# A change to a kernel

A Trainium2 kernel in raw Bass. Each change is traced through the code before it is run; then its result is given, and at the end why.

## The inputs

From the reference program:

~~~python
D_MODEL = 1024
BATCH = 1
SEQ = 1024
DEPTH = 1
PLE_DIM = 256
GDN_HEADS = 4
GDN_HEAD_DIM = 128
GDN_WIDTH = GDN_HEADS * GDN_HEAD_DIM
GDN_CONV = 4
GDN_CHUNK = 64
SB_HEADS = 8
SB_HEAD_DIM = 64
SB_WIDTH = SB_HEADS * SB_HEAD_DIM
SB_BLOCK = 128
D_MIX = GDN_WIDTH + SB_WIDTH
IN_COLS = 4 * GDN_WIDTH + 2 * GDN_HEADS + 3 * SB_WIDTH
N_GROUPS = 8
EXPERTS_PER_GROUP = 8
N_EXPERTS = N_GROUPS * EXPERTS_PER_GROUP
TOP_K = 2
D_EXPERT = D_MODEL // 4
MOE_BLOCK = 128
EPS = 1e-6
kernel_name = 'hybrid_gdn_stickbreak_hmoe_block'
_drawn_inputs = setup_inputs
def setup_inputs(seed: int = 0) -> dict:
    key = jax.random.key(seed)
    ks = jax.random.split(key, 22)
    f32 = jnp.float32
    def normal(k, shape, scale):
        return jax.random.normal(k, shape, f32) * scale
    def gain(k, shape):
        return 1.0 + 0.02 * jax.random.normal(k, shape, f32)
    return {
        'x': normal(ks[0], (BATCH, SEQ, D_MODEL), 1.0),
        'p': normal(ks[1], (DEPTH, BATCH, SEQ, PLE_DIM), 1.0),
        'ln_mix': gain(ks[2], (DEPTH, D_MODEL)),
        'w_in': normal(ks[3], (DEPTH, D_MODEL, IN_COLS), D_MODEL ** -0.5),
        'conv_w': normal(ks[4], (DEPTH, GDN_CONV, 3 * GDN_WIDTH), GDN_CONV ** -0.5),
        'a_log': jnp.log(jax.random.uniform(ks[5], (DEPTH, GDN_HEADS), f32, 1.0, 16.0)),
        'dt_bias': normal(ks[6], (DEPTH, GDN_HEADS), 0.1),
        'gdn_norm_w': gain(ks[7], (DEPTH, GDN_HEAD_DIM)),
        'sb_norm_w': gain(ks[8], (DEPTH, SB_HEAD_DIM)),
        'w_out': normal(ks[9], (DEPTH, D_MIX, D_MODEL), D_MIX ** -0.5),
        'ln_moe': gain(ks[10], (DEPTH, D_MODEL)),
        'w_router_group': normal(ks[11], (DEPTH, D_MODEL, N_GROUPS), D_MODEL ** -0.5),
        'b_router_group': normal(ks[12], (DEPTH, N_GROUPS), 0.01),
        'w_router_expert': normal(ks[13], (DEPTH, D_MODEL, N_EXPERTS), D_MODEL ** -0.5),
        'b_router_expert': normal(ks[14], (DEPTH, N_EXPERTS), 0.01),
        'w_expert_gate': normal(ks[15], (DEPTH, N_EXPERTS, D_MODEL, D_EXPERT), D_MODEL ** -0.5),
        'w_expert_up': normal(ks[16], (DEPTH, N_EXPERTS, D_MODEL, D_EXPERT), D_MODEL ** -0.5),
        'w_expert_down': normal(ks[17], (DEPTH, N_EXPERTS, D_EXPERT, D_MODEL), D_EXPERT ** -0.5),
        'ln_ple': gain(ks[18], (DEPTH, D_MODEL)),
        'w_ple_gate': normal(ks[19], (DEPTH, D_MODEL, D_MODEL), D_MODEL ** -0.5),
        'w_ple_proj': normal(ks[20], (DEPTH, PLE_DIM, D_MODEL), PLE_DIM ** -0.5),
        'ln_final': gain(ks[21], (D_MODEL,)),
    }
def setup_inputs(seed=0):
    import zlib
    import numpy as np
    out = dict(_drawn_inputs(seed))
    spreads = {}
    factors = {'a_log': 5.089,
     'dt_bias': 8.0,
     'gdn_norm_w': 5.471,
     'sb_norm_w': 3.176,
     'ln_moe': 3.077,
     'b_router_group': 6.598,
     'b_router_expert': 6.183,
     'ln_ple': 8.0,
     'ln_final': 2.748}
    for name, (base, spread) in spreads.items():
        noise = np.random.default_rng([zlib.crc32(name.encode()), seed]).standard_normal(out[name].shape)
        drawn = base * np.exp(spread * noise) if base else spread * noise
        out[name] = jnp.asarray(drawn.astype(out[name].dtype))
    for name, factor in factors.items():
        out[name] = (out[name] * factor).astype(out[name].dtype)
    return out
~~~

## The kernel

This version passes the check below. Parts that the changes do not touch are left out, as marked.

~~~python
import numpy as np
import concourse.bass as bass
from concourse import mybir
from contextlib import ExitStack
F32 = mybir.dt.float32
BF16 = mybir.dt.bfloat16
I32 = mybir.dt.int32
U32 = mybir.dt.uint32
ALU = mybir.AluOpType
ACT = mybir.ActivationFunctionType
AX = mybir.AxisListType
ds = bass.ds
P = 128
SEQ, D = 1024, 1024
NT = SEQ // P
KT = D // P
GH, GD, CONV = 4, 128, 4
GW = GH * GD
SH, SD = 8, 64
SW = SH * SD
# ... lines 21 to 25 left out
NQK = 2 * GH
NQKV = 3 * GH
NSQK = 2 * SW // P
# ... lines 29 to 35 stand in the diff
    consts = {
# ... lines 37 to 55 stand in the diff
    NCT = NQKV + NSQK
    NZ = GW + 2 * GH
    ZH = NZ // 2
    rows_v = rows_d.rearrange("(n t h) p -> t n (h p)", n=3, t=NT)
    with ExitStack() as ctx:
        sb = lambda n, s, d=F32: ctx.enter_context(nc.sbuf_tensor(n, s, d))
        pb = lambda n, s, d=F32: ctx.enter_context(nc.psum_tensor(n, s, d))
        sems = []
        def sem(n):
            sems.append(nc.alloc_semaphore(n))
            return sems[-1]
# ... lines 67 to 69 left out
        u_sb = sb("u_sb", [P, 2, CONV - 1 + SEQ])
        cacc = sb("cacc", [P, SEQ])
# ... lines 72 to 86 left out
        g = sb("g_dec", [P, TH])
        dl = sb("dl", [P, TH])
        egc = sb("egc", [P, TH])
        rt = sb("rt", [P, NT, NQK])
# ... lines 91 to 101 stand in the diff
        ps_gate = pb("ps_gate", [P, 512])
        pst = [ps[1][:].rearrange("p (k n) -> p k n", k=KT), psk[:].rearrange("p a (k n) -> p (a k) n", n=P)]
        ps_taps = ps_small[:, 0:CONV * NQKV]
        psn = ps_small[:, 64:64 + NT * NQK].rearrange("p (t c) -> p t c", t=NT)
        p_cum = ps_gate[:, 0:2 * TH].rearrange("p (a i) -> p a i", a=2)
# ... lines 107 to 111 left out
        y_stored = [sem("y_stored_even"), sem("y_stored_odd")]
        ch_done, ch_copied, conv_done, conv_step, silu_done, sqr_done, ssq_done = (sem(n) for n in (
            "ch_done", "ch_copied", "conv_done", "conv_step", "silu_done", "sqr_done", "ssq_done"))
        wz_in, wv_in, ones_done, pad_done, tok_done, tok_read, z_stored = (sem(n) for n in (
            "wz_in", "wv_in", "ones_done", "pad_done", "tok_done", "tok_read", "z_stored"))
        hp_in, upto_in, v_step, a_step, pe_cum, rows_tr, rows_ok, rows_st = (sem(n) for n in (
            "hp_in", "upto_in", "v_step", "a_step", "pe_cum", "rows_tr", "rows_ok", "rows_st"))
# ... lines 119 to 124 stand in the diff
            def _(sp):
                def load_w(ct):
# ... lines 127 to 132 stand in the diff
                        sp.dma_start(ident[:], A["c_ident"]).then_inc(const_in, 16)
                        sp.dma_start(lnw[:], A["ln_mix"][0].rearrange("(p k) -> p k", k=KT)).then_inc(const_in, 16)
# ... lines 135 to 139 left out
                sp.dma_start(hp[:, 0, :], A["a_log"][0:1, :].to_broadcast([P, GH])).then_inc(hp_in, 16)
                sp.dma_start(hp[:, 1, :], A["dt_bias"][0:1, :].to_broadcast([P, GH])).then_inc(hp_in, 16)
                sp.dma_start(upto[:], A["c_upto"]).then_inc(upto_in, 16)
                for ct in range(NCT):
# ... lines 144 to 146 left out
                    if ct == NQK:
                        sp.wait_ge(tok_done, 2 * NT)
                        sp.dma_start(w_tok[:, :, 0:SW], w_v[:, :, C_SV:C_SV + SW]).then_inc(wv_in, 16)
                        sp.wait_ge(tok_read, 2 * NT)
                        sp.dma_start(S["z_d"].rearrange("(t p) n -> p t n", p=P), z_sb).then_inc(z_stored, 16)
                    if ct < NQKV:
                        sp.wait_ge(silu_done, ct + 1)
                        sp.dma_start(qkv_d[ct * P:(ct + 1) * P, :], y_sb[:, ct % 2]).then_inc(y_stored[ct % 2], 16)
                    else:
                        sp.wait_ge(ch_copied, ct + 1)
                        sp.dma_start(sqk_d[(ct - NQKV) * P:(ct - NQKV + 1) * P, :], y_sb[:, ct % 2]).then_inc(y_stored[ct % 2], 16)
                    if ct == NQK + 2:
                        sp.wait_ge(rows_ok, 1)
                        sp.dma_start(rows_d, rows_sb[:]).then_inc(rows_st, 16)
# ... lines 161 to 173 stand in the diff
                def transposes(t):
                    pe.wait_ge(xn_done, t + 1)
# ... lines 176 to 197 left out
                def token_rows(m, t, bank, c0, n):
                    if m >= 2:
                        pe.wait_ge(tok_read, m - 1)
                    for k in range(KT):
# ... lines 202 to 207 stand in the diff
                    transposes(t)
                project(0, 0)
# ... lines 210 to 223 left out
                for ct in range(NQK, NCT):
# ... lines 225 to 230 left out
                        pe.matmul(p_cum[:, 1, :], ones[:], g[:], start=True, stop=True).then_inc(pe_cum, 1)
                    if ct == NQK + 2:
# ... lines 233 to 238 stand in the diff
            @block.scalar
            def _(act):
# ... lines 241 to 247 left out
                def conv_and_silu(ct):
# ... lines 249 to 252 left out
                    act.activation(u_sb[:, s, CONV - 1:], ps[s][:], ACT.Copy).then_inc(ch_copied, 1)
                    act.wait_ge(conv_done, ct + 1)
                    if ct >= 2:
                        act.wait_ge(y_stored[s], 16 * (ct // 2))
                    act.activation(y_sb[:, s], cacc[:], ACT.Silu).then_inc(silu_done, 1)
# ... lines 258 to 263 left out
                for t in range(NT):
                    act.wait_ge(tok_done, 2 * t + 1)
                    act.activation(z_sb[:, t, 0:ZH], psk[:, 0, 0:ZH], ACT.Silu).then_inc(tok_read, 1)
                    act.wait_ge(tok_done, 2 * t + 2)
                    act.activation(z_sb[:, t, ZH:GW], psk[:, 1, 0:GW - ZH], ACT.Silu)
                    act.activation(ba_sb[:, t, :], psk[:, 1, GW - ZH:ZH], ACT.Copy).then_inc(tok_read, 1)
# ... lines 270 to 275 left out
                act.wait_ge(tok_read, 2 * NT)
# ... lines 277 to 280 left out
                conv_and_silu(NQK + 1)
# ... lines 282 to 284 left out
                act.activation(col_last[:], p_cum[:, 1, :], ACT.Exp).then_inc(a_step, 1)
# ... lines 286 to 303 stand in the diff
            @block.vector
            def _(dve):
                dve.memset(ones[:], 1.0).then_inc(ones_done, 1)
                for s in range(2):
                    dve.memset(u_sb[:, s, 0:CONV - 1], 0.0).then_inc(pad_done, 1)
# ... lines 309 to 311 left out
                for t in range(NT + 1):
# ... lines 313 to 317 left out
                    if t >= 1:
                        dve.wait_ge(tr_done, t)
                        dve.tensor_tensor(hT[:, :, (t - 1) * P:t * P], pst[(t - 1) % 2],
                                          lnw[:].unsqueeze(2).to_broadcast([P, KT, P]), ALU.mult).then_inc(hT_done, 1)
                def convolve(ct):
# ... lines 323 to 326 left out
                    dve.tensor_scalar(cacc[:], u_sb[:, s, CONV - 1:], taps[:, CONV - 1, ct:ct + 1], None, ALU.mult).then_inc(conv_step, 1)
                    for i in range(CONV - 1):
                        dve.wait_ge(conv_step, ct * (CONV - 1) + i + 1)
                        dve.scalar_tensor_tensor(cacc[:], u_sb[:, s, i:i + SEQ], taps[:, i, ct:ct + 1], cacc[:],
                                                 ALU.mult, ALU.add).then_inc(conv_step if i < CONV - 2 else conv_done, 1)
# ... lines 332 to 341 left out
                dve.wait_ge(tok_read, 2 * NT)
# ... lines 343 to 346 left out
                dve.wait_ge(ssq_done, NQK)
# ... lines 348 to 371 left out
                convolve(NQK + 2)
# ... lines 373 to 378 stand in the diff
                    row = lambda n: row_b[:, s, n, :].rearrange("p (h i) -> p h i", h=GH)
                    b3 = lambda v: v[:, hs].unsqueeze(2).to_broadcast([P, GH, P])
                    dve.wait_ge(row_in[s], 16 * (c // 2 + 1))
                    if c >= 2:
                        dve.wait_ge(mat_done, c - 1)
                    dve.tensor_tensor(dec[:, s], row(0), b3(cols[:, 0, :]), ALU.subtract).then_inc(diff_step, 1)
# ... lines 385 to 387 left out
                    dve.tensor_tensor(dec[:, s], dec[:, s], b3(r_k), ALU.mult).then_inc(dk_done, 1)
# ... lines 389 to 394 stand in the diff
                pool.wait_ge(nh_done, 1)
                for t in range(NT):
                    pool.wait_ge(ss_done, t + 1)
                    pool.tensor_scalar(rsx[:, t:t + 1], ssx[:, t:t + 1], 1.0 / D, EPS, ALU.mult, ALU.add).then_inc(ms_done, 1)
                    pool.wait_ge(ms_done, t + 1)
                    pool.tensor_tensor(rsx[:, t:t + 1], rsx[:, t:t + 1], neghalf[:], ALU.pow).then_inc(rs_done, 1)
                for c in range(NT):
                    s = c % 2
                    hs = slice(c * GH, (c + 1) * GH)
                    pool.wait_ge(egr_done, c + 1)
                    pool.wait_ge(row_in[s], 16 * (c // 2 + 1))
                    pool.tensor_tensor(row_q[:, hs], egr[:, s], row_b[:, s, 1, :].rearrange("p (h i) -> p h i", h=GH), ALU.mult).then_inc(rq_done, 1)
                    pool.wait_ge(mat_done, c + 1)
# ... lines 408 to 414 stand in the diff
NS = len(STRIPS)
def stage_mixers(nc, A, S):
# ... lines 417 to 423 stand in the diff
    with ExitStack() as ctx:
        sb = lambda n, s, d=F32: ctx.enter_context(nc.sbuf_tensor(n, s, d))
# ... lines 426 to 432 stand in the diff
        qk_st = sb("qk_st", [SD, 2, 2, SEQ])
        rem = sb("rem", [P, 2, 512])
        brk = sb("brk", [P, 2, 512])
        Pm = sb("Pm", [P, 2, SEQ + 1])
# ... lines 437 to 443 left out
        chunk_in = [sem("chunk_in0"), sem("chunk_in1")]
        head_in = [sem("head_in0"), sem("head_in1")]
        setup = sem("m_setup")
# ... lines 447 to 462 stand in the diff
            with e.Fori(0, NT // 2) as j:
                for s in range(2):
                    body(j, s, 2 * j + s)
        with nc.Block() as block:
            @block.sync
            def _(sp):
                def load(i, s):
                    sp.dma_start(gst[:, s], qkv_v[:, :, ds(i * P, P)]).then_inc(chunk_in[s], 16)
                    sp.dma_start(qk_st[:, s], sqk_v[:, :, ds(i, 1), :].rearrange("p a h t -> p a (h t)")).then_inc(head_in[s], 16)
                sp.dma_start(masks[:], A["c_masks"]).then_inc(mask_in, 16)
                load(0, 0)
                load(1, 1)
                with sp.Fori(0, NT // 2 - 1) as j:
                    for s in range(2):
                        i = 2 * j + s
                        sp.wait_ge(S_ok, i + 2)
                        sp.wait_ge(log_done, i * NS + NS)
                        sp.sem_inc(passed, 1)
                        sp.wait_ge(qe_ok, i + 1)
                        sp.sem_inc(passed, 1)
                        load(i + 2, s)
            @block.tensor
            def _(pe):
                hd = lambda x, h: x[:, h, :]
                def logits(i, s, j, k):
                    t, c0, c1 = STRIPS[k]
# ... lines 489 to 497 left out
                def transposes(i, k):
                    t, c0, c1 = STRIPS[k]
# ... lines 500 to 504 left out
                def weighted(i, k):
                    t, c0, c1 = STRIPS[k]
# ... lines 507 to 509 left out
                    first = c1 == (t + 1) * P
                    n = (c1 - c0) // P
                    for b in range(n):
                        last = pe.matmul(OB[:, t, :], wT[:, k % 2, b * P:(b + 1) * P], v_sb[:, c0 // P + b, ds(i * SD, SD)],
                                         start=first and b == 0, stop=c0 == 0 and b == n - 1)
# ... lines 515 to 526 stand in the diff
                        last.then_inc(qk_done, 1)
                    elif piece == "vt_kt":
# ... lines 529 to 559 stand in the diff
                            last = pe.matmul(GA[:, h, :], hd(k, h), St[:, h, :], start=True, stop=True)
# ... lines 561 to 567 stand in the diff
                    elif piece == "ods":
                        pe.wait_ge(qe_ok, i + 1)
                        pe.wait_ge(VN_ok, i + 1)
                        for h in range(GH):
                            pe.matmul(GB[:, h, :], qe[:, h, :], St[:, h, :], start=True, stop=False)
                            last = pe.matmul(GB[:, h, :], QKT[:, h, :], VN[:, h, :], start=False, stop=True)
                        last.then_inc(o_done, 1)
                        for h in range(GH):
                            last = pe.matmul(GA[:, h, :], kd[:, h, :], VN[:, h, :], start=True, stop=True)
                        last.then_inc(ds_done, 1)
                pe.wait_ge(setup, 3)
                pe.wait_ge(pool_step, 4)
# ... lines 580 to 585 stand in the diff
                            logits(i, s, j, k)
# ... lines 587 to 596 left out
            def _(act):
                flat = lambda x: x[:].rearrange("p h n -> p (h n)")
                def breaks(i, k):
                    t, c0, c1 = STRIPS[k]
# ... lines 601 to 605 left out
                def evacuate(i, k):
                    t, c0, c1 = STRIPS[k]
# ... lines 608 to 610 left out
                    act.activation(wT[:, k % 2, 0:n], TB[k % 2][:, 0:n], ACT.Copy).then_inc(ev_done, 1)
                def delta(piece, i):
# ... lines 613 to 621 stand in the diff
                    elif piece == "ods":
                        act.wait_ge(o_done, i + 1)
                        act.activation(mx[:, ds(i, 1), 0:GW].rearrange("p a n -> p (a n)"), flat(GB), ACT.Copy).then_inc(O_ok, 1)
                act.sem_inc(sig_done, 2)
                act.sem_inc(ev_done, 2)
                act.sem_inc(at_done, 1)
                act.sem_inc(O_ok, 1)
                def body(j, s, i):
# ... lines 630 to 639 left out
                    act.activation(mx[:, :, ds(i * SD + GW, SD)], OB[:], ACT.Copy).then_inc(at_done, 1)
                both(body, act)
            @block.vector
            def _(dve):
                dve.memset(St[:], 0.0).then_inc(setup, 1)
                for n in range(2):
                    dve.memset(Pm[:, n, SEQ:SEQ + 1], 1.0).then_inc(setup, 1)
                dve.wait_ge(setup, 3)
                dve.sem_inc(S_ok, 1)
                dve.wait_ge(mask_in, 16)
                def scan(i, k):
                    t, c0, c1 = STRIPS[k]
# ... lines 652 to 656 left out
                    out = Pm[:, t % 2, o + c0:o + c1]
                    dve.tensor_tensor_scan(out[:, ::-1], rem[:, k % 2, 0:n][:, ::-1], rem[:, k % 2, 0:n][:, ::-1],
                                           Pm[:, t % 2, o + c1:o + c1 + 1], ALU.mult, ALU.bypass).then_inc(scan_done, 1)
# ... lines 660 to 668 stand in the diff
                        dve.wait_ge(vt_done, i + 1)
# ... lines 670 to 693 stand in the diff
                        dve.wait_ge(ks_done, i + 1)
                        for h in range(GH):
                            last = dve.scalar_tensor_tensor(R[:, h, :], GA[:, h, :], coef[:, ds(i * GH + h, 1)], vb[:, h, :], ALU.mult, ALU.add)
                        last.then_inc(R_ok, 1)
                    elif piece == "ods":
                        dve.wait_ge(ds_done, i + 2)
                        dve.wait_ge(Sg_ok, i + 1)
                        dve.tensor_tensor(St[:], Sg[:], GA[:], ALU.add).then_inc(S_ok, 1)
# ... lines 702 to 709 left out
                both(body, dve)
            @block.gpsimd
            def _(pool):
                pool.sem_inc(w_done, 2)
                pool.memset(negb[:], 0.0).then_inc(pool_step, 1)
                pool.memset(identb[:], 0.0).then_inc(pool_step, 1)
                pool.wait_ge(pool_step, 2)
                pool.affine_select(out=negb[:], in_=negb[:], compare_op=ALU.is_gt, fill=-1e30, base=0,
# ... lines 718 to 724 stand in the diff
                    o = SEQ - (t + 1) * P
                    pool.wait_ge(scan_done, i * NS + (k + 1))
                    pool.wait_ge(tr_done, i * NS + (k + 1))
                    pool.tensor_tensor(wt[:, k % 3, 0:n], brk[:, k % 2, 0:n], Pm[:, t % 2, o + c0 + 1:o + c1 + 1],
                                       ALU.mult).then_inc(w_done, 1)
# ... lines 730 to 740 stand in the diff
                        weights(i, k)
# ... lines 742 to 750 left out
def stage_output_projection(nc, A, S):
    ident, mx, lg_sb = (S[n] for n in ("ident", "mx", "lg_sb"))
# ... lines 753 to 756 left out
    with ExitStack() as ctx:
        sb = lambda n, s, d=F32: ctx.enter_context(nc.sbuf_tensor(n, s, d))
        pb = lambda n, s, d=F32: ctx.enter_context(nc.psum_tensor(n, s, d))
        sem = lambda n: ctx.enter_context(nc.semaphore(n))
# ... lines 761 to 786 left out
        passed = sem("o_passed")
        h_out = [sem("h_out0"), sem("h_out1")]
        with nc.Block() as block:
            @block.sync
            def _(sp):
                def load_rows(t, s):
                    sp.dma_start(x_sb[:, s], x_v[:, ds(t, 1), :].rearrange("p a d -> p (a d)")).then_inc(x_in[s], 16)
                    sp.dma_start(z_sb[:, s], z_v[:, ds(t, 1), :].rearrange("p a n -> p (a n)")).then_inc(z_in[s], 16)
# ... lines 795 to 806 left out
                sp.dma_start(b_r[:, 0:NG], A["b_router_group"][0:1, :].to_broadcast([P, NG])).then_inc(small_in, 16)
                sp.dma_start(b_r[:, NG:NR], A["b_router_expert"][0:1, :].to_broadcast([P, NE])).then_inc(small_in, 16)
# ... lines 809 to 981 left out
def stage_route(nc, A, S):
    lg, gates, onehot, rank, npass = (S[n] for n in ("lg_sb", "gates", "onehot", "rank", "npass"))
    with ExitStack() as ctx:
        sb = lambda n, s, d=F32: ctx.enter_context(nc.sbuf_tensor(n, s, d))
        pb = lambda n, s, d=F32: ctx.enter_context(nc.psum_tensor(n, s, d))
        sem = lambda n: ctx.enter_context(nc.semaphore(n))
# ... lines 988 to 996 left out
        before = sb("before", [P, P], BF16)
# ... lines 998 to 1002 left out
        with nc.Block() as block:
            @block.gpsimd
            def _(pool):
# ... lines 1006 to 1010 left out
                pool.affine_select(out=before[:], in_=before[:], compare_op=ALU.is_gt, fill=0.0, base=0,
                                   pattern=[[1, P]], channel_multiplier=-1).then_inc(g_ok, 1)
# ... lines 1013 to 1088 left out
def stage_experts(nc, A, S):
    onehot, rank, npass, ident = S["onehot"], S["rank"], S["npass"], S["ident"]
    h_d, y_d, w_gu, gu_in = S["h_d"], S["y_d"], S["w_gu"], S["gu_in"]
# ... lines 1092 to 1094 left out
    with ExitStack() as ctx:
        sb = lambda n, s, d=F32: ctx.enter_context(nc.sbuf_tensor(n, s, d))
        pb = lambda n, s, d=F32: ctx.enter_context(nc.psum_tensor(n, s, d))
        sem = lambda n: ctx.enter_context(nc.semaphore(n))
# ... lines 1099 to 1111 left out
        hs = sb("hs", [P, DE])
# ... lines 1113 to 1124 left out
        passed = sem("e_passed")
        hot_ok, tab_pe, tab_step, tab_ok = sem("hot_ok"), sem("tab_pe"), sem("tab_step"), sem("tab_ok")
        xt_done, xT_ok, gu_done, sg_ok, hs_ok, ht_done, hT_ok, y_done, ys_ok = (sem(n) for n in (
# ... lines 1128 to 1351 left out
def stage_per_layer_embedding(nc, A, S):
    ident, x_sb, gates, w_g = (S[n] for n in ("ident", "mx", "gates", "w_g"))
# ... lines 1354 to 1357 left out
    with ExitStack() as ctx:
        sb = lambda n, s, d=F32: ctx.enter_context(nc.sbuf_tensor(n, s, d))
        pb = lambda n, s, d=F32: ctx.enter_context(nc.psum_tensor(n, s, d))
        sem = lambda n: ctx.enter_context(nc.semaphore(n))
# ... lines 1362 to 1377 left out
        passed = sem("f_passed")
# ... lines 1379 to 1381 left out
        x2_step, x2_ok, s2_ok, r2_step, r2_ok, xn_ok, xt_done, xT_ok = (sem(n) for n in (
# ... lines 1383 to 1386 left out
        with nc.Block() as block:
# ... lines 1388 to 1462 left out
            def _(dve):
                def combine(t, s, nth):
# ... lines 1465 to 1469 left out
                    if not (isinstance(t, int) and t < 2):
                        dve.wait_ge(xt_done, t - 1)
                    dve.tensor_scalar(xn[:, s], xrow(t), ss[:, s, 0:1], None, ALU.mult).then_inc(xn_ok, 1)
                def embed(t, s):
# ... lines 1474 to 1477 left out
                    dve.tensor_tensor(xrow(t), xrow(t), gt[:], ALU.add).then_inc(x3_ok, 1)
# ... lines 1479 to 1497 left out
            def _(pe):
                def transposes(t, s, first, nth):
# ... lines 1500 to 1510 left out
                    last.then_inc(xt_done, 1)
# ... lines 1512 to 1537 left out
                tiles_skewed(pe, step)
# ... lines 1539 to 1545 stand in the diff
        keep(whole, "ident", [P, P])
        keep(whole, "mx", [P, NT, D])
        with ExitStack() as mixing:
            keep(mixing, "v_sb", [P, NT, SW])
            for name in ("decay_qk", "decay_kk", "row_q"):
                keep(mixing, name, [P, TH, P])
# ... lines 1552 to 1559 stand in the diff
        S["w_g"] = S["w_gu"][:, 0].rearrange("p (k n) -> p k n", k=KT)
        S["gu_in"] = [whole.enter_context(nc.semaphore(f"gu_in{s}")) for s in range(2)]
        keep(whole, "lnp", [P, KT])
# ... lines 1563 to 1575 left out
    arrays, A = {}, {}
# ... lines 1577 to 1579 left out
        A[name] = nc.dram_tensor(f"in_{name}", a.shape, mybir.dt.from_np(a.dtype), kind="ExternalInput").ap()
# ... lines 1581 to 1584 left out
~~~

## The check

Each version is built for the chip and then run in the instruction-level simulator with its race detector on. The run must end, and the outputs must be finite and agree with the reference within bounds. A version can fail by a data race, a semaphore race, a deadlock, NaN or inf, wrong values, a read of memory that it has not written, or a refusal by the build. The simulator fills memory that was never written with NaN and refuses most reads of bytes that still belong to an earlier tile. The race detector takes semaphore waits and drains, with what follows from them, as order. Queue order serves between TensorE's matmuls and transposes, except in the row-tile case below; on another engine it does not order a compute instruction's write after an earlier compute instruction's read, whatever the distance. It also counts as data races, when nothing orders them, two engines on one PSUM bank and 32-partition quadrant, reads included; two matmuls from different row tiles of one tiling mode into one bank and quadrant; and two Pool instructions in which different Q7 cores both read or both write the same 16 partitions, the cores being counted from each operand's start partition. A wait on an engine's compute instruction covers its earlier compute instructions. Most reads of SBUF or PSUM bytes last written under another tensor's name are refused, padding included.

## Change 1, to the kernel above

~~~diff
--- before.py
+++ after.py
@@ -29,7 +29,8 @@
 TH = NT * GH
 NG, EPG, NE, DE, PLE = 8, 8, 64, 256, 256
 EPS = 1e-6
-LEVELS = 7
+BS = 32
+NBLK = P // BS
 def shape_constants():
     i = np.arange(P)
     row, col = i[:, None], i[None, :]
@@ -37,19 +38,15 @@
         "c_ident": np.eye(P, dtype=np.float32),
         "c_upto": (row <= col).astype(np.float32),
     }
-    masks = np.zeros((P, LEVELS, 2, P), np.int32)
-    for n in range(LEVELS):
-        s = 1 << n
-        m = ((row // s) == (col // s) + 1) & ((row // s) % 2 == 1)
-        masks[:, n, 0] = m
-        masks[:, n, 1] = m.T
-    consts["c_masks"] = masks
+    below = lambda s: ((row // s) == (col // s) + 1) & ((row // s) % 2 == 1)
+    consts["c_masks"] = np.stack([below(BS), below(2 * BS).T], 1).astype(np.int32)
     return consts
 def stage_front(nc, A, S):
     x, w_in = A["x"], A["w_in"][0]
     x_tok = x[0].rearrange("(t p) d -> p t d", p=P)
     w_v = w_in.rearrange("(p k) c -> p k c", k=KT)
-    qkv_d, sqk_d, rows_d = S["qkv_d"], S["sqk_d"], S["rows_d"]
+    qkv_d, sqk_d, rows_d, lb_d, xb_d = S["qkv_d"], S["sqk_d"], S["rows_d"], S["lb_d"], S["xb_d"]
+    x_diag = S["x_diag"]
     ident, v_sb, mx = S["ident"], S["v_sb"], S["mx"]
     decay_qk, decay_kk, row_q = S["decay_qk"], S["decay_kk"], S["row_q"]
     beta, col_kd, col_last, coef = S["beta"], S["col_kd"], S["col_last"], S["coef"]
@@ -91,11 +88,16 @@
         r_k = sb("r_k", [P, TH])
         cols = sb("cols", [P, 3, TH])
         rows_sb = sb("rows_sb", [3 * TH, P])
+        kst = sb("kst", [P, 2, GH, P])
         x_sb = mx
         z_sb = mx[:, 0:NT // 2, :].rearrange("p a (b n) -> p (a b) n", b=2)
         xn = [row_b[:, s].rearrange("p n m -> p (n m)")[:, 0:D] for s in range(2)]
         dec = sq_sb[:, 0].rearrange("p (s h i) -> p s h i", s=2, h=GH)
         egr = sq_sb[:, 1].rearrange("p (s h i) -> p s h i", s=2, h=GH)
+        l_blk = cacc[:].rearrange("p (j i) -> p j i", j=BS)
+        x_blk = u_sb[:, 0, 0:BS * BS].rearrange("p (i c) -> p i c", i=BS)
+        outer = u_sb[:, 1, 0:BS * BS]
+        k_v = qkv_d[GW:2 * GW].rearrange("(h p) t -> p h t", p=P)
         ps = [pb("ps0", [P, SEQ]), pb("ps1", [P, SEQ])]
         psk = pb("psk", [P, 2, 512])
         ps_small = pb("ps_small", [P, 512])
@@ -119,6 +121,9 @@
         row_in = [sem("row_in0"), sem("row_in1")]
         egr_done, diff_step, diff_done, exp_done, dk_done, mat_done, rq_done = (sem(n) for n in (
             "egr_done", "diff_step", "diff_done", "exp_done", "dk_done", "mat_done", "rq_done"))
+        k_in = [sem("k_in0"), sem("k_in1")]
+        sel_done, kk_done, lt_done, lb_st, lb_in, inv_step, inv_done, xb_st, xd_in = (sem(n) for n in (
+            "sel_done", "kk_done", "lt_done", "lb_st", "lb_in", "inv_step", "inv_done", "xb_st", "xd_in"))
         column = lambda ct: ct * P if ct < NQKV else C_SQ + (ct - NQKV) * P
         with nc.Block() as block:
             @block.sync
@@ -127,6 +132,13 @@
                     sp.dma_start(w_ct[:, ct % 2], w_v[:, :, column(ct):column(ct) + P]).then_inc(w_in_sem[ct % 2], 16)
                 def load_rows(c):
                     sp.dma_start(row_b[:, c % 2], rows_v[c].unsqueeze(0).to_broadcast([P, 3, GH * P])).then_inc(row_in[c % 2], 16)
+                def load_k(c):
+                    sp.dma_start(kst[:, c % 2], k_v[:, :, c * P:(c + 1) * P]).then_inc(k_in[c % 2], 16)
+                def store_blocks(c0, c1):
+                    for b in range(NBLK):
+                        d = slice(b * BS, (b + 1) * BS)
+                        sp.dma_start(lb_d[c0 * GH:c1 * GH, b].rearrange("n j i -> j n i"),
+                                     decay_kk[d, c0 * GH:c1 * GH, d]).then_inc(lb_st, 16)
                 for t in range(NT):
                     sp.dma_start(x_sb[:, t, :], x_tok[:, t, :]).then_inc(x_in[t], 16)
                     if t == 0:
@@ -161,13 +173,35 @@
                         sp.wait_ge(rows_st, 16)
                         load_rows(0)
                         load_rows(1)
-                    if NQKV <= ct < NQKV + NT - 2:
-                        c = ct - NQKV
-                        sp.wait_ge(mat_done, c + 1)
-                        sp.wait_ge(rq_done, c + 1)
-                        load_rows(c + 2)
+                        for s in range(2):
+                            sp.wait_ge(y_stored[s], 16 * (NQK // 2))
+                        load_k(0)
+                        load_k(1)
+                    if NQKV <= ct < NQKV + NT // 2:
+                        for c in (2 * (ct - NQKV), 2 * (ct - NQKV) + 1):
+                            if c + 2 < NT:
+                                sp.wait_ge(mat_done, c + 1)
+                                sp.wait_ge(rq_done, c + 1)
+                                load_rows(c + 2)
+                                sp.wait_ge(kk_done, c + 1)
+                                load_k(c + 2)
+                    if ct == NQKV + 3:
+                        sp.wait_ge(lt_done, NT // 2)
+                        store_blocks(0, NT // 2)
+                    if ct == NQKV + 4:
+                        sp.wait_ge(lt_done, NT)
+                        store_blocks(NT // 2, NT)
+                    if ct == NQKV + 5:
+                        sp.wait_ge(lb_st, 16 * 2 * NBLK)
+                        sp.dma_start(l_blk, lb_d.rearrange("n b j i -> (n b) j i")).then_inc(lb_in, 16)
+                sp.wait_ge(inv_done, 1)
+                sp.dma_start(xb_d.rearrange("n b i c -> (n b) i c"), x_blk).then_inc(xb_st, 16)
+                sp.wait_ge(xb_st, 16)
+                for b in range(NBLK):
+                    sp.dma_start(x_diag[b * BS:(b + 1) * BS], xb_d[:, b].rearrange("n i c -> i n c")).then_inc(xd_in, 16)
                 for s in range(2):
                     sp.wait_ge(y_stored[s], 16 * (NCT // 2))
+                sp.wait_ge(xd_in, 16 * NBLK)
                 sp.wait_ge(z_stored, 16)
             @block.tensor
             def _(pe):
@@ -202,6 +236,13 @@
                         last = pe.matmul(psk[:, bank, 0:n], hT[:, k, t * P:(t + 1) * P], w_tok[:, k, c0:c0 + n],
                                          start=k == 0, stop=k == KT - 1)
                     last.then_inc(tok_done, 1)
+                def gram(c):
+                    pe.wait_ge(k_in[c % 2], 16 * (c // 2 + 1))
+                    if c >= 2:
+                        pe.wait_ge(lt_done, c - 1)
+                    for h in range(GH):
+                        last = pe.matmul(psk[:, c % 2, h * P:(h + 1) * P], kst[:, c % 2, h, :], kst[:, c % 2, h, :], start=True, stop=True)
+                    last.then_inc(kk_done, 1)
                 pe.wait_ge(const_in, 48)
                 pe.transpose(ps_taps, taps_in[:], ident[0:CONV * NQKV, 0:CONV * NQKV]).then_inc(taps_tr, 1)
                 for t in range(NT // 2):
@@ -233,6 +274,12 @@
                         pe.wait_ge(v_step, 16)
                         pe.wait_ge(a_step, 7)
                         pe.transpose(p_rows, cols[:].rearrange("p n i -> p (n i)"), ident[:]).then_inc(rows_tr, 1)
+                    if ct == NQKV:
+                        pe.wait_ge(tok_read, 2 * NT)
+                    if NQKV <= ct < NQKV + NT // 2:
+                        gram(2 * (ct - NQKV))
+                        gram(2 * (ct - NQKV) + 1)
+                pe.wait_ge(lt_done, NT)
                 pe.wait_ge(wv_in, 16)
                 for t in range(NT):
                     token_rows(2 * NT + t, t, t % 2, 0, SW)
@@ -286,18 +333,22 @@
                 act.activation(egc[:], cols[:, 0, :], ACT.Exp).then_inc(a_step, 1)
                 conv_and_silu(NQK + 2)
                 conv_and_silu(NQK + 3)
-                for c in range(NSQK):
-                    ct = NQKV + c
+                def copy_channels(ct):
                     s = ct % 2
                     act.wait_ge(ch_done, ct + 1)
                     act.wait_ge(y_stored[s], 16 * (ct // 2))
                     act.activation(y_sb[:, s], ps[s][:], ACT.Copy).then_inc(ch_copied, 1)
+                for c in range(NT):
+                    if c % 2 == 0:
+                        copy_channels(NQKV + c // 2)
                     act.wait_ge(row_in[c % 2], 16 * (c // 2 + 1))
                     if c >= 2:
                         act.wait_ge(rq_done, c - 1)
                     act.activation(egr[:, c % 2].rearrange("p h i -> p (h i)"), row_b[:, c % 2, 0, :], ACT.Exp).then_inc(egr_done, 1)
                     act.wait_ge(diff_done, c + 1)
                     act.activation(dec[:, c % 2], dec[:, c % 2], ACT.Exp).then_inc(exp_done, 1)
+                for ct in range(NQKV + NT // 2, NCT):
+                    copy_channels(ct)
                 for t in range(NT):
                     act.wait_ge(tok_done, 2 * NT + t + 1)
                     act.activation(v_sb[:, t, :], psk[:, t % 2, :], ACT.Copy).then_inc(tok_read, 1)
@@ -373,6 +424,12 @@
                 dve.wait_ge(rows_tr, 1)
                 dve.tensor_copy(rows_sb[:], p_rows).then_inc(rows_ok, 1)
                 convolve(NQK + 3)
+                def triangle(c):
+                    hs = slice(c * GH, (c + 1) * GH)
+                    dve.wait_ge(kk_done, c + 1)
+                    dve.wait_ge(sel_done, c + 1)
+                    dve.tensor_tensor(decay_kk[:, hs].rearrange("p h i -> p (h i)"), decay_kk[:, hs].rearrange("p h i -> p (h i)"),
+                                      psk[:, c % 2, :], ALU.mult).then_inc(lt_done, 1)
                 for c in range(NT):
                     s = c % 2
                     hs = slice(c * GH, (c + 1) * GH)
@@ -389,6 +446,23 @@
                     dve.wait_ge(dk_done, c + 1)
                     dve.tensor_tensor(decay_qk[:, hs], dec[:, s], row(1), ALU.mult)
                     dve.tensor_tensor(decay_kk[:, hs], dec[:, s], row(2), ALU.mult).then_inc(mat_done, 1)
+                    if c >= 2:
+                        triangle(c - 2)
+                triangle(NT - 2)
+                triangle(NT - 1)
+                dve.memset(u_sb[:, 0, 0:BS * BS], 0.0).then_inc(inv_step, 1)
+                dve.wait_ge(inv_step, 1)
+                dve.memset(u_sb[:, 0, 0:BS * BS:BS + 1], 1.0).then_inc(inv_step, 1)
+                dve.wait_ge(lb_in, 16)
+                for j in range(BS - 1):
+                    m, n = BS - 1 - j, j + 1
+                    o = outer[:, 0:m * n].rearrange("p (i c) -> p i c", i=m)
+                    dve.wait_ge(inv_step, 2 + 2 * j)
+                    dve.tensor_tensor(o, l_blk[:, j, j + 1:].unsqueeze(2).to_broadcast([P, m, n]),
+                                      x_blk[:, j, 0:n].unsqueeze(1).to_broadcast([P, m, n]), ALU.mult).then_inc(inv_step, 1)
+                    dve.wait_ge(inv_step, 3 + 2 * j)
+                    dve.tensor_tensor(x_blk[:, j + 1:, 0:n], x_blk[:, j + 1:, 0:n], o, ALU.add).then_inc(
+                        inv_step if j < BS - 2 else inv_done, 1)
             @block.gpsimd
             def _(pool):
                 pool.memset(neghalf[:], -0.5).then_inc(nh_done, 1)
@@ -408,7 +482,7 @@
                     pool.affine_select(out=decay_qk[:, hs], in_=decay_qk[:, hs], compare_op=ALU.is_ge, fill=0.0, base=0,
                                        pattern=[[0, GH], [1, P]], channel_multiplier=-1)
                     pool.affine_select(out=decay_kk[:, hs], in_=decay_kk[:, hs], compare_op=ALU.is_gt, fill=0.0, base=0,
-                                       pattern=[[0, GH], [1, P]], channel_multiplier=-1)
+                                       pattern=[[0, GH], [1, P]], channel_multiplier=-1).then_inc(sel_done, 1)
         nc.clear_and_free_semaphores(sems)
         nc.all_engine_barrier()
 STRIPS = [(t, c0, min(c0 + 512, (t + 1) * P)) for t in range(NT) for c0 in ((512, 0) if t >= 4 else (0,))]
@@ -417,7 +491,7 @@
     ident, masks = S["ident"], S["masks"]
     decay_qk, decay_kk, row_q = S["decay_qk"], S["decay_kk"], S["row_q"]
     beta, col_kd, col_last, coef = S["beta"], S["col_kd"], S["col_last"], S["coef"]
-    v_sb, mx = S["v_sb"], S["mx"]
+    v_sb, mx, x_diag = S["v_sb"], S["mx"], S["x_diag"]
     qkv_v = S["qkv_d"].rearrange("(n p) t -> p n t", p=P)
     sqk_v = S["sqk_d"].rearrange("(a h p) t -> p a h t", a=2, p=SD)
     assert SH == NT
@@ -426,7 +500,7 @@
         pb = lambda n, s, d=F32: ctx.enter_context(nc.psum_tensor(n, s, d))
         sem = lambda n: ctx.enter_context(nc.semaphore(n))
         gst = sb("gst", [P, 2, NQKV, P])
-        LT, X, XT, Y = (sb(n, [P, GH, P]) for n in ("LT", "X", "XT", "Y"))
+        X, XT, Y = (sb(n, [P, GH, P]) for n in ("X", "XT", "Y"))
         QKT, vb, kd, qe, R, VN = (sb(n, [P, GH, P]) for n in ("QKT", "vb", "kd", "qe", "Rr", "VN"))
         St, Sg = sb("St", [P, GH, P]), sb("Sg", [P, GH, P])
         GA, GB, GC = (pb(n, [P, GH, P]) for n in ("GA", "GB", "GC"))
@@ -447,16 +521,16 @@
         mask_in = sem("mask_in")
         passed = sem("passed")
         pool_step = sem("pool_step")
-        kk_done, qk_done, vt_done, kt_done, lt_done = (sem(n) for n in ("kk_done", "qk_done", "vt_done", "kt_done", "lt_done"))
+        qk_done, vt_done, kt_done, xt_done, XT_ok = (sem(n) for n in ("qk_done", "vt_done", "kt_done", "xt_done", "XT_ok"))
         y_done, z_done, ks_done, vn_done, o_done, ds_done = (sem(n) for n in ("y_done", "z_done", "ks_done", "vn_done", "o_done", "ds_done"))
-        LT_ok, QKT_ok, vb_ok, kd_ok, X_ok, R_ok, Sg_ok, S_ok = (sem(n) for n in (
-            "LT_ok", "QKT_ok", "vb_ok", "kd_ok", "X_ok", "R_ok", "Sg_ok", "S_ok"))
+        QKT_ok, vb_ok, kd_ok, X_ok, R_ok, Sg_ok, S_ok = (sem(n) for n in (
+            "QKT_ok", "vb_ok", "kd_ok", "X_ok", "R_ok", "Sg_ok", "S_ok"))
         Y_ok, VN_ok, O_ok, init_ok, qe_ok = (sem(n) for n in ("Y_ok", "VN_ok", "O_ok", "init_ok", "qe_ok"))
         log_done, sig_done, scan_done, w_done, tr_done, ev_done, pv_done, at_done = (sem(n) for n in (
             "log_done", "sig_done", "scan_done", "w_done", "wtr_done", "ev_done", "pv_done", "at_done"))
         STEPS = NS + 3
-        LV = LEVELS - 1
-        pieces = ["kk_qk", "vt_kt", "lt"] + [f"{a}{n}" for n in range(1, LEVELS) for a in "yz"] + ["ks", "vn", "ods"]
+        LV = 2
+        pieces = ["y1", "qk", "z1", "vt_kt", "y2", "z2", "ks", "vn", "ods"]
         def pieces_at(pos):
             return [p for n, p in enumerate(pieces) if n * (2 * STEPS) // len(pieces) == pos]
         def both(body, e):
@@ -515,12 +589,8 @@
                     last.then_inc(pv_done, 1)
                 def delta(piece, j, s, i):
                     q, k, v = gst[:, s, 0:GH], gst[:, s, GH:2 * GH], gst[:, s, 2 * GH:3 * GH]
-                    if piece == "kk_qk":
+                    if piece == "qk":
                         pe.wait_ge(chunk_in[s], j * 16 + 16)
-                        pe.wait_ge(S_ok, i + 1)
-                        for h in range(GH):
-                            last = pe.matmul(GA[:, h, :], hd(k, h), hd(k, h), start=True, stop=True)
-                        last.then_inc(kk_done, 1)
                         pe.wait_ge(O_ok, i + 1)
                         for h in range(GH):
                             last = pe.matmul(GB[:, h, :], hd(k, h), hd(q, h), start=True, stop=True)
@@ -529,31 +599,35 @@
                         for h in range(GH):
                             last = pe.transpose(GC[:, h, :], hd(v, h), ident[:])
                         last.then_inc(vt_done, 1)
-                        pe.wait_ge(LT_ok, i + 1)
                         for h in range(GH):
                             last = pe.transpose(GA[:, h, :], hd(k, h), ident[:])
                         last.then_inc(kt_done, 1)
-                    elif piece == "lt":
-                        pe.wait_ge(QKT_ok, i + 1)
-                        for h in range(GH):
-                            last = pe.transpose(GB[:, h, :], LT[:, h, :], ident[:])
-                        last.then_inc(lt_done, 1)
-                        pe.wait_ge(vb_ok, i + 1)
-                        pe.wait_ge(kd_ok, i + 1)
                     elif piece[0] == "y":
                         n = int(piece[1])
-                        pe.wait_ge(X_ok, i * LEVELS + n)
+                        if n == 1:
+                            pe.wait_ge(S_ok, i + 1)
+                            pe.wait_ge(init_ok, i + 1)
+                        else:
+                            pe.wait_ge(vb_ok, i + 1)
+                            pe.wait_ge(kd_ok, i + 1)
+                            pe.wait_ge(X_ok, i * LV + 1)
                         for h in range(GH):
-                            last = pe.matmul(GA[:, h, :], LT[:, h, :], X[:, h, :], start=True, stop=True)
+                            last = pe.matmul(GA[:, h, :], decay_kk[:, ds(i * GH + h, 1), :].rearrange("p a n -> p (a n)"), X[:, h, :], start=True, stop=True)
                         last.then_inc(y_done, 1)
+                        for h in range(GH):
+                            last = pe.transpose(GC[:, h, :], X[:, h, :], ident[:])
+                        last.then_inc(xt_done, 1)
                     elif piece[0] == "z":
                         n = int(piece[1])
                         pe.wait_ge(Y_ok, i * LV + n)
-                        if n < LV:
-                            for h in range(GH):
-                                pe.matmul(GB[:, h, :], XT[:, h, :], Y[:, h, :], start=True, stop=True)
+                        pe.wait_ge(XT_ok, i * LV + n)
+                        if n == 1:
+                            pe.wait_ge(QKT_ok, i + 1)
                         for h in range(GH):
-                            last = pe.matmul(GC[:, h, :], Y[:, h, :], XT[:, h, :], start=True, stop=True)
+                            if n == 1:
+                                last = pe.matmul(GB[:, h, :], XT[:, h, :], Y[:, h, :], start=True, stop=True)
+                            else:
+                                last = pe.matmul(GC[:, h, :], Y[:, h, :], XT[:, h, :], start=True, stop=True)
                         last.then_inc(z_done, 1)
                     elif piece == "ks":
                         for h in range(GH):
@@ -561,7 +635,7 @@
                         last.then_inc(ks_done, 1)
                     elif piece == "vn":
                         pe.wait_ge(R_ok, i + 1)
-                        pe.wait_ge(X_ok, (i + 1) * LEVELS)
+                        pe.wait_ge(X_ok, (i + 1) * LV)
                         for h in range(GH):
                             last = pe.matmul(GC[:, h, :], XT[:, h, :], R[:, h, :], start=True, stop=True)
                         last.then_inc(vn_done, 1)
@@ -580,6 +654,7 @@
                 pe.sem_inc(tr_done, 3)
                 pe.sem_inc(pv_done, 2)
                 pe.sem_inc(ds_done, 1)
+                pe.sem_inc(xt_done, 1)
                 def body(j, s, i):
                     for k in range(STEPS):
                         if k < NS:
@@ -613,9 +688,9 @@
                     if piece[0] == "y":
                         n = int(piece[1])
                         act.wait_ge(y_done, i * LV + n)
-                        if n == 1:
-                            act.wait_ge(ds_done, i + 1)
                         act.activation(flat(Y), flat(GA), ACT.Copy).then_inc(Y_ok, 1)
+                        act.wait_ge(xt_done, i * LV + n + 1)
+                        act.activation(flat(XT), flat(GC), ACT.Copy).then_inc(XT_ok, 1)
                     elif piece == "vn":
                         act.wait_ge(vn_done, i + 1)
                         act.activation(flat(VN), flat(GC), ACT.Copy).then_inc(VN_ok, 1)
@@ -660,9 +735,7 @@
                 def delta(piece, j, s, i):
                     b3 = lambda x: x.rearrange("p t h -> p (t h)").unsqueeze(2).to_broadcast([P, GH, P])
                     hs = ds(i * GH, GH)
-                    if piece == "kk_qk":
-                        dve.wait_ge(kk_done, i + 1)
-                        dve.tensor_tensor(LT[:], GA[:], decay_kk[:, hs, :], ALU.mult).then_inc(LT_ok, 1)
+                    if piece == "qk":
                         dve.wait_ge(qk_done, i + 1)
                         dve.tensor_tensor(QKT[:], GB[:], decay_qk[:, hs, :], ALU.mult).then_inc(QKT_ok, 1)
                     elif piece == "vt_kt":
@@ -670,24 +743,13 @@
                         dve.tensor_tensor(vb[:], GC[:], b3(beta[:, ds(i, 1), :]), ALU.mult).then_inc(vb_ok, 1)
                         dve.wait_ge(kt_done, i + 1)
                         dve.tensor_tensor(kd[:], GA[:], col_kd[:, hs].unsqueeze(2).to_broadcast([P, GH, P]), ALU.mult).then_inc(kd_ok, 1)
-                    elif piece == "lt":
-                        m = lambda n, tr: masks[:, n, tr, :].unsqueeze(1).to_broadcast([P, GH, P])
-                        dve.wait_ge(init_ok, i + 1)
-                        dve.wait_ge(lt_done, i + 1)
-                        dve.sem_inc(passed, 1)
-                        dve.copy_predicated(X[:], m(0, 0), GB[:])
-                        dve.wait_ge(LT_ok, i + 1)
-                        dve.sem_inc(passed, 1)
-                        dve.copy_predicated(XT[:], m(0, 1), LT[:]).then_inc(X_ok, 1)
                     elif piece[0] == "z":
                         n = int(piece[1])
-                        m = lambda tr: masks[:, n, tr, :].unsqueeze(1).to_broadcast([P, GH, P])
                         dve.wait_ge(z_done, i * LV + n)
-                        dve.wait_ge(X_ok, i * LEVELS + n)
+                        dve.wait_ge(XT_ok, i * LV + n)
                         dve.sem_inc(passed, 1)
-                        if n < LV:
-                            dve.copy_predicated(X[:], m(0), GB[:])
-                        dve.copy_predicated(XT[:], m(1), GC[:]).then_inc(X_ok, 1)
+                        to, of = (X, GB) if n == 1 else (XT, GC)
+                        dve.copy_predicated(to[:], masks[:, n - 1, :].unsqueeze(1).to_broadcast([P, GH, P]), of[:]).then_inc(X_ok, 1)
                     elif piece == "ks":
                         dve.wait_ge(S_ok, i + 1)
                         dve.tensor_tensor(Sg[:], St[:], col_last[:, hs].unsqueeze(2).to_broadcast([P, GH, P]), ALU.mult).then_inc(Sg_ok, 1)
@@ -718,7 +780,8 @@
                                    pattern=[[-1, P]], channel_multiplier=1).then_inc(pool_step, 1)
                 pool.affine_select(out=identb[:], in_=identb[:], compare_op=ALU.not_equal, fill=1.0, base=0,
                                    pattern=[[-1, P]], channel_multiplier=1).then_inc(pool_step, 1)
-                pool.wait_ge(pool_step, 4)
+                pool.memset(X[:], 0.0).then_inc(pool_step, 1)
+                pool.wait_ge(pool_step, 5)
                 def weights(i, k):
                     t, c0, c1 = STRIPS[k]
                     n = c1 - c0
@@ -730,11 +793,14 @@
                 def body(j, s, i):
                     for k in range(NS):
                         if k == 1:
+                            pool.wait_ge(xt_done, i * LV + 1)
+                            for b in range(NBLK):
+                                d = slice(b * BS, (b + 1) * BS)
+                                if b % 2:
+                                    pool.memset(X[d, :, (b - 1) * BS:b * BS], 0.0)
+                                last = pool.tensor_copy(X[d, :, d], x_diag[d, ds(i * GH, GH), :])
+                            last.then_inc(init_ok, 1)
                             pool.wait_ge(ds_done, i + 1)
-                            ib = ident[:].unsqueeze(1).to_broadcast([P, GH, P])
-                            pool.sem_inc(passed, 1)
-                            pool.tensor_copy(X[:], ib)
-                            pool.tensor_copy(XT[:], ib).then_inc(init_ok, 1)
                             pool.wait_ge(chunk_in[s], j * 16 + 16)
                             hs = ds(i * GH, GH)
                             pool.tensor_tensor(qe[:], gst[:, s, 0:GH], row_q[:, hs, :], ALU.mult).then_inc(qe_ok, 1)
@@ -1539,7 +1605,8 @@
 def build_program(nc, A):
     dram = lambda n, s: nc.dram_tensor(n, s, F32, kind="Internal").ap()
     S = {"qkv_d": dram("qkv_d", [3 * GW, SEQ]), "sqk_d": dram("sqk_d", [2 * SW, SEQ]), "z_d": dram("z_d", [SEQ, GW]),
-         "rows_d": dram("rows_d", [3 * TH, P]), "h_d": dram("h_d", [SEQ, D]), "y_d": dram("y_d", [2 * SEQ, D])}
+         "rows_d": dram("rows_d", [3 * TH, P]),
+         "lb_d": dram("lb_d", [TH, NBLK, BS, BS]), "xb_d": dram("xb_d", [TH, NBLK, BS, BS]), "h_d": dram("h_d", [SEQ, D]), "y_d": dram("y_d", [2 * SEQ, D])}
     with ExitStack() as whole:
         def keep(stack, name, shape, dtype=F32):
             S[name] = stack.enter_context(nc.sbuf_tensor(name, shape, dtype))
@@ -1552,8 +1619,9 @@
             keep(mixing, "beta", [P, NT, GH])
             for name in ("col_kd", "col_last", "coef"):
                 keep(mixing, name, [P, TH])
+            keep(mixing, "x_diag", [P, TH, BS])
             stage_front(nc, A, S)
-            keep(mixing, "masks", [P, LEVELS, 2, P], I32)
+            keep(mixing, "masks", [P, 2, P], I32)
             stage_mixers(nc, A, S)
         keep(whole, "gates", [P, 2, NT])
         keep(whole, "w_gu", [P, 2, KT * D])
~~~

### Trace

1. The diff, hunk by hunk.
   - Constants: `LEVELS` gives way to `BS=32`, `NBLK=4`; `c_masks` becomes [128,2,128].
   - Front buffers: new `kst`, with `l_blk` over `cacc` and `x_blk`, `outer` over `u_sb`; new semaphores.
   - Front SP: `load_k`, `store_blocks`, and round trips through `lb_d` and `xb_d` into `x_diag`.
   - Front PE: `gram` into `psk`. Front ACT: copies are spread over chunk trips. Front DVE: `triangle` and a 31-trip substitution. Front Pool: `sel_done`.
   - Mixers: `LT` and the "lt" piece go; nine pieces remain, `LV=2`; `XT` now comes from a PE transpose through `GC` and ACT.
   - Mixers Pool: a full `memset` of `X`, then per head `tensor_copy` and `memset` on 32-partition slices.
   - Build: `lb_d`, `xb_d`, `x_diag` [128,32,32], and smaller masks.

2. Can `load_k(0)` read stale k rows? k is channels 4..7. At ct=10 SP has passed `silu_done` 11. ACT waited for `y_stored[0]` 80 before silu 10 and for `y_stored[1]` 64 before silu 9. The waits at 64 are already implied, although stores 8 to 10 share those semaphores. The source is landed.

3. Does the front lock up?
   - At ct=12 PE issues gram 0 and 1. SP then loads rows and k for chunks 2 and 3 after `mat_done`, `rq_done` and `kk_done` 1 and 2.
   - At ct=13, gram(2) needs `lt_done` 1. That is `triangle(0)` in DVE trip c=2, which needs ACT's `copy_channels(13)`, whose projection belongs to the same or an earlier PE trip.
   - At the last trip, ct=15, gram 6 and 7 need `lt_done` 5 and 6, from DVE trips 6 and 7. ACT c=6 copies channel 15. The projection call's place is in omitted lines, but the printed counts close.
   - `store_blocks(4,8)` at ct=16 waits for `lt_done` 8, produced by the tail triangles.

4. `psk` banks: gram c uses bank c%2 and waits for `lt_done` c-1, so the DVE read two chunks back is over. The first gram waits for `tok_read` 16, and the v projection waits for `lt_done` 8. No shared bank is left open.

5. Aliases in the front.
   - `cacc` is refilled by DMA after SP passed `silu_done` 12, so its last reader has finished. DVE waits for `lb_in` 16 before reading.
   - `u_sb` is cleared by DVE after `exp_done` waits, which follow ACT's `conv_done` waits for channels 10 and 11. The old reads are ordered.

6. Substitution counts: the memsets give `inv_step` 1 and 2. At j=0 the product waits for 2 and the add for 3; at j=15 they wait for 32 and 33; at j=30 for 62 and 63, then `inv_done`. `outer` needs at most 16*16=256 elements. `decay_kk` holds [j,i] with i>j, so `l_blk[:,j,j+1:]` is column j of L, and forward substitution is right. The x store waits for `inv_done`, and x_diag loads wait for `xb_st` 16.

7. Mixer algebra: `decay_kk` as the stationary operand gives Y=LX. z1 gives X L X under mask 32; z2 gives its transpose under the transposed mask 64. `X_ok` counts 2 per head, and "vn" waits for 2(i+1). Values agree.

8. Mixer PSUM.
   - y1 writes `GA` and `GC` after `S_ok` i+1, which follows the `VN` read of `GC` through ds.
   - z1 writes `GB` after `QKT_ok`. vt_kt overwrites `GC` and `GA` after z1's `XT_ok` and `Y_ok`.
   - y2 waits for `vb_ok`, `kd_ok` and `X_ok`; z2 waits for `XT_ok` before rewriting `GC`. ods rewrites `GB` after y2's `X_ok`. Nothing is open here.

9. `X` between heads: Pool waits for `xt_done` 2i+1. The initial 1 serves head 0; at i=3 the value 7 means y2 of head 2 finished, hence all reads of `X`. Odd slices clear the block that z1 filled. Full zeros were written before `pool_step` 5 was waited for, so unwritten bytes are not read.

10. Does PE waiting for `init_ok` at position 0 lock up? Pool initialises at k==1, after `weights(i,0)`. That needs scan 0, hence logits(i,0), which the printed PE loop issues at the start of the step. `tr_done` has a head start of 3. The ACT and DVE step order is in omitted lines, so a deadlock is not shown.

11. The new Pool slices against their neighbours. The check counts cores from each operand's start partition and bars different cores from both writing one group of 16 partitions without order. The rule includes read-read pairs, so it concerns the partition group and not only equal bytes. The Trainium skill's GPSIMD page says consecutive Pool instructions are no barrier between cores.
    - `weights(i,0)` writes `wt` over 128 partitions: cores 2 and 3 write 32..63.
    - For b=1, `pool.memset(X[d, :, (b - 1) * BS:b * BS], 0.0)` starts at partition 32, so cores 0 and 1 write 32..63.
    - The wait between is `pool.wait_ge(xt_done, i * LV + 1)`. At i=0 it is 1, met by `pe.sem_inc(xt_done, 1)`, which does not depend on the weights instruction. At i=3 it is 7, reached by the previous head's y2, also unrelated to this head's `w_done`.

12. Does something else order that pair? `w_done` is incremented but no Pool wait on it appears. The PE consumer of strip 0 feeds `tr_done`, and Pool tests none of its later values between the two instructions. After the slices, at i=0 `ds_done` 1 and `chunk_in` 16 also do not depend on the slice copies; then `qe`, full width, writes 32..63 from cores 2 and 3. The reads collide too: `x_diag[d]` from cores 0 and 1, then `gst` and `row_q` from cores 2 and 3. The full `memset(X)` is covered by `pool_step` 5.

13. Space: the front gains 8 KiB from `kst` and `x_diag`, and the mixers lose `LT` and most masks but also hold `x_diag`. The front total cannot be fully formed from the printed lines.

14. Ranking: the front should run through and the mixer arithmetic holds. The first fault met is expected in the mixers at head 0, where Pool slices at partitions 32, 64 and 96 sit unordered beside full-width Pool instructions. That holds on every schedule, since program order supplies no Pool core ordering. The forecast is a data race, with doubt over whether the detector limits the pair to common bytes.

Verdict before the run: it fails with a data race (chance of passing: 27 in 100).

### Result

The version was refused by the build.

~~~text
AssertionError: a register-held lhsT / LDWEIGHTS address is not supported with float32 operands
  line 670, in _: both(body, pe)
  line 539, in both: body(j, s, 2 * j + s)
  line 663, in body: delta(p, j, s, i)
  line 615, in delta: last = pe.matmul(GA[:, h, :], decay_kk[:, ds(i * GH + h, 1), :].rearrange("p a n -> p (a n)"), X[:, h, :], start=True, stop=True)
~~~

## Trying a fix

The build stops while PE is traced, in piece `y1`. The message's lines 670, 539 and 663 are callers; line 615 is the matmul whose first operand is `decay_kk[:, ds(i * GH + h, 1), :]`. `both` runs the body under `Fori`, so `i` is a register value and the float32 stationary address is register-held. The change set this off by dropping `LT`, whose slices have fixed addresses. Swapping operands would give Y transposed, which neither product in "z" can use. One repair is to place each head's triangle at a fixed address before `y1` and keep it until `y2` has read it. Pool already waits for the previous `y2` and signals `init_ok`, so the copy belongs there. It is full-width, so it and the 32-partition slices also need the order between Q7 cores that steps 11 and 12 found missing.

~~~diff
--- before.py
+++ after.py
@@ -501,5 +501,5 @@
         sem = lambda n: ctx.enter_context(nc.semaphore(n))
         gst = sb("gst", [P, 2, NQKV, P])
-        X, XT, Y = (sb(n, [P, GH, P]) for n in ("X", "XT", "Y"))
+        LT, X, XT, Y = (sb(n, [P, GH, P]) for n in ("LT", "X", "XT", "Y"))
         QKT, vb, kd, qe, R, VN = (sb(n, [P, GH, P]) for n in ("QKT", "vb", "kd", "qe", "Rr", "VN"))
         St, Sg = sb("St", [P, GH, P]), sb("Sg", [P, GH, P])
@@ -522,5 +522,5 @@
         passed = sem("passed")
         pool_step = sem("pool_step")
-        qk_done, vt_done, kt_done, xt_done, XT_ok = (sem(n) for n in ("qk_done", "vt_done", "kt_done", "xt_done", "XT_ok"))
+        qk_done, vt_done, kt_done, xt_done, XT_ok, LT_ok = (sem(n) for n in ("qk_done", "vt_done", "kt_done", "xt_done", "XT_ok", "LT_ok"))
         y_done, z_done, ks_done, vn_done, o_done, ds_done = (sem(n) for n in ("y_done", "z_done", "ks_done", "vn_done", "o_done", "ds_done"))
         QKT_ok, vb_ok, kd_ok, X_ok, R_ok, Sg_ok, S_ok = (sem(n) for n in (
@@ -613,5 +613,5 @@
                             pe.wait_ge(X_ok, i * LV + 1)
                         for h in range(GH):
-                            last = pe.matmul(GA[:, h, :], decay_kk[:, ds(i * GH + h, 1), :].rearrange("p a n -> p (a n)"), X[:, h, :], start=True, stop=True)
+                            last = pe.matmul(GA[:, h, :], LT[:, h, :], X[:, h, :], start=True, stop=True)
                         last.then_inc(y_done, 1)
                         for h in range(GH):
@@ -795,4 +795,8 @@
                         if k == 1:
                             pool.wait_ge(xt_done, i * LV + 1)
+                            pool.sem_inc(passed, 1)
+                            pool.tensor_copy(LT[:], decay_kk[:, ds(i * GH, GH), :]).then_inc(LT_ok, 1)
+                            pool.wait_ge(LT_ok, i + 1)
+                            pool.sem_inc(passed, 1)
                             for b in range(NBLK):
                                 d = slice(b * BS, (b + 1) * BS)
@@ -801,4 +805,5 @@
                                 last = pool.tensor_copy(X[d, :, d], x_diag[d, ds(i * GH, GH), :])
                             last.then_inc(init_ok, 1)
+                            pool.wait_ge(init_ok, i + 1)
                             pool.wait_ge(ds_done, i + 1)
                             pool.wait_ge(chunk_in[s], j * 16 + 16)
~~~

Every stationary operand in the printed mixer code now has a fixed address. `xt_done` 2i+1 covers the old reads of `LT`, and `init_ok` covers the copy for both y pieces. `LT_ok` puts the slices after `weights(i, 0)` and the copy; the `init_ok` wait puts `qe` after the slices. `LT` takes 2 KiB, yet the mixers stay 2 KiB below the original. The remaining risk is a cycle through left-out ACT or DVE step order, or an unseen front fault. Chance of passing: 72 in 100.

The patched version passed the check.

The run confirms that the build accepts the fixed `LT` address and that the checked run ends with correct values and no race; the patched version was not run on a chip. The patch cures the fault. It gives up reading `decay_kk` in place: `LT` returns, filled by a Pool copy per chunk. The `LT_ok` and `init_ok` waits on Pool answer a core hazard that no run tested alone, so their need is reasoned and not proven by a run.

## Why change 1 failed

The rule is the build's own: with float32 operands, the stationary operand of a matmul needs an address known when the kernel is built. `decay_kk` is kept with the default dtype, `F32`, so the rule applies to it. Before the change the operand was `LT[:, h, :]`, whose address is fixed because `h` is a Python integer. The build stops there, so the simulator never starts.

On a chip. The build refuses this version, so no program exists and nothing reaches a chip.

The trace in hindsight. Step 7 passed over the fault. Its algebra holds, but it took `decay_kk` as "the stationary operand" and checked only that Y=LX. It did not test whether that operand could be built. The printed `weighted` shows the form that passes: `wT[:, k % 2, b * P:(b + 1) * P]` is the stationary operand, and `ds(i * SD, SD)` stands only in the moving `v_sb`.

Steps 11 and 12 named a second hazard: partition-sliced Pool instructions beside full-width ones, with different cores on partitions 32..63. Their reasoning holds, but the build stopped first, so no run shows the race. The patched version keeps the slices and orders them: Pool waits for `LT_ok` before them and for `init_ok` before `qe`. Step 14 was wrong to expect the race as the first fault met.

To carry over. When a change gives a float32 matmul a new stationary operand, as here from a fixed scratch tile to a larger array indexed inside a `Fori` body, check whether its address now depends on a register. This build accepts such an offset in the moving operand or in a Pool copy, but not in `lhsT` with float32 operands.
